# A change to a kernel

A Trainium2 kernel in Tile. Each change is traced through the code before it is run; then its result is given, and at the end why.

## The inputs

From the reference program:

~~~python
D_MODEL = 1024
BATCH = 1
SEQ = 256
DEPTH = 2
SSD_D_INNER = D_MODEL
SSD_HEADDIM = 64
SSD_HEADS = SSD_D_INNER // SSD_HEADDIM
SSD_GROUPS = 2
SSD_HPG = SSD_HEADS // SSD_GROUPS
SSD_STATE = 128
SSD_CONV = 4
SSD_CHUNK = 128
SSD_CONV_DIM = SSD_D_INNER + 2 * SSD_GROUPS * SSD_STATE
RET_HEADS = 4
RET_QK_DIM = 128
RET_HEAD_V = D_MODEL // RET_HEADS
RET_CHUNK = 128
ROPE_BASE = 10000.0
ATT_Q_HEADS = 16
ATT_KV_HEADS = 2
ATT_GROUP = ATT_Q_HEADS // ATT_KV_HEADS
ATT_HEAD_DIM = D_MODEL // ATT_Q_HEADS
WINDOW = 128
ATT_BLOCK = 128
REL_BUCKETS = 32
REL_MAX_EXACT = REL_BUCKETS // 2
REL_MAX_DIST = 128
N_BRANCH = 3
BRANCH_WIDTH = D_MODEL
D_FF = 2816
EPS = 1e-6
NEG = -1e30
IN_WIDTH = sum(IN_SPLIT_SIZES)
kernel_name = "hybrid_ssd_retention_swa_macaron"
~~~

The reference program's inputs, by name, type and shape:

~~~text
x: float32 [1, 256, 1024]
ffn1_pre_g: float32 [2, 1024]
ffn1_post_g: float32 [2, 1024]
w_ffn1_in: float32 [2, 1024, 5632]
w_ffn1_out: float32 [2, 2816, 1024]
mix_pre_g: float32 [2, 1024]
mix_post_g: float32 [2, 1024]
w_in: float32 [2, 1024, 10000]
conv_w: float32 [2, 4, 1536]
conv_b: float32 [2, 1536]
dt_bias: float32 [2, 16]
a_log: float32 [2, 16]
d_skip: float32 [2, 16]
ssd_norm_g: float32 [2, 1024]
ret_gn_g: float32 [2, 1024]
attn_sinks: float32 [2, 16]
rel_bias: float32 [32, 16]
b_gate: float32 [2, 3072]
w_branch: float32 [2, 3, 1024, 1024]
w_out: float32 [2, 1024, 1024]
ffn2_pre_g: float32 [2, 1024]
ffn2_post_g: float32 [2, 1024]
w_ffn2_in: float32 [2, 1024, 5632]
w_ffn2_out: float32 [2, 2816, 1024]
~~~

## The kernel

This version passes the check below. Parts that the changes do not touch are left out, as marked.

~~~python
import math
from contextlib import ExitStack
import numpy as np
import concourse.bass as bass
import concourse.tile as tile
from concourse import mybir
F32 = mybir.dt.float32
R = mybir.dt.float32r
AF = mybir.ActivationFunctionType
ALU = mybir.AluOpType
AX = mybir.AxisListType
P = 128
T = 256
NT = 2
D = 1024
DEPTH = 2
DFF = 2816
EPS = 1e-6
NEG = -1e30
KD = D // P
KF = DFF // P
NFC = DFF // 256
AK0, DT0, AQ0, RQ0, RK0 = 6672, 2560, 5648, 2576, 3088
RV0, RG0, XBC0, Z0, GATE0 = 3600, 4624, 1024, 0, 6928
WIN_COLS = [AQ0, AQ0 + 512, RQ0, RK0, RV0, XBC0, RV0 + 512, XBC0 + 512, RG0, XBC0 + 1024, RG0 + 512,
            GATE0 + 2 * D, GATE0 + 2 * D + 512, Z0, Z0 + 512,
            GATE0 + D, GATE0 + D + 512, GATE0, GATE0 + 512]
N4, N2, N1 = 17, 10, 6
DEBUG = 0
class Trunk:
    def __init__(self, ctx, tc, A, last=None):
        self.tc, self.nc, self.A = tc, tc.nc, A
        pool = lambda name, bufs, **k: ctx.enter_context(tc.tile_pool(name=name, bufs=bufs, **k))
        self.const = pool("const", 1)
        self.big = pool("big", 1)
        self.rawp = pool("raw", 4)
        self.hlp = pool("hl", 8)
        self.gp = pool("gain", 2)
        self.sm = pool("small", 3)
        self.dram = pool("dram", 1, space=bass.MemoryType.DRAM)
        self.acc = pool("acc", 5, space=bass.MemoryType.PSUM)
        self.pst = pool("pst", 3, space=bass.MemoryType.PSUM)
        self.gens = []
    def t4(self, shape, dtype=F32, name="t4"):
        return self.big.tile([P] + shape, dtype, tag="t4", name=name, bufs=N4)
    def t2(self, shape, dtype=F32, name="t2"):
        return self.big.tile([P] + shape, dtype, tag="t2", name=name, bufs=N2)
    def t1(self, shape, dtype=F32, name="t1"):
        return self.big.tile([P] + shape, dtype, tag="t1", name=name, bufs=N1)
    def split(self, hi, lo, src):
        nc = self.nc
        nc.scalar.copy(out=hi, in_=src)
        nc.vector.tensor_tensor(out=lo, in0=src, in1=hi.bitcast(F32), op=ALU.subtract)
    def units(self, w_ap, u, width=512, fine=False):
        nc = self.nc
        out = []
        for h in range(2):
            raw = self.rawp.tile([P, 2, width], F32, tag="raw", name="raw")
            nc.sync.dma_start(out=raw, in_=w_ap[2 * u + h].rearrange("p (k n) -> p k n", k=2))
            hl = self.hlp.tile([P, 2, 2, width], R, tag="hl", name="hl")
            if fine:
                for k in range(2):
                    self.split(hl[:, 0, k], hl[:, 1, k], raw[:, k])
            else:
                self.split(hl[:, 0], hl[:, 1], raw)
            out += [(hl[:, 0, k], hl[:, 1, k]) for k in range(2)]
        return out
    def mm3(self, ps, xh, xl, wh, wl, start, stop):
        mm = self.nc.tensor.matmul
        mm(ps, xh, wl, start=start, stop=False)
        mm(ps, xh, wh, start=False, stop=False)
        mm(ps, xl, wh, start=False, stop=stop)
    def gemm(self, xT, t, slots, width=512):
        ps = self.acc.tile([P, 512], F32, tag="acc", name="acc")
        n = len(slots)
        ts = slice(t * P, t * P + P)
        for k, (wh, wl) in enumerate(slots):
            x = xT[k // 2]
            self.mm3(ps[:, :width], x[:, k % 2, 0, ts], x[:, k % 2, 1, ts], wh, wl, k == 0, k == n - 1)
        return ps
    def gemmT(self, ps, xT, slots, c0):
        for k, (wh, wl) in enumerate(slots):
            x = xT[k // 2]
            cs = slice(c0, c0 + P)
            self.mm3(ps, wh[:, cs], wl[:, cs], x[:, k % 2, 0], x[:, k % 2, 1], k == 0, k == len(slots) - 1)
    def swiglu(self, a, b):
        nc = self.nc
        sl = self.t1([256], name="sl")
        nc.scalar.activation(out=sl, in_=a, func=AF.Silu)
        h = self.t1([256], name="h")
        nc.vector.tensor_tensor(out=h, in0=sl, in1=b, op=ALU.mult)
        return h
    def gain(self, name, l, off=0):
        g = self.gp.tile([P, D], F32, tag="gain", name="gain")
        self.nc.sync.dma_start(out=g, in_=self.A[name][l, off:off + D].partition_broadcast(P))
        return g
    def small(self, n=1, name="s"):
        return self.sm.tile([P, n], F32, tag=f"sm{n}_{name}", name=name)
    def rstd(self, ss, eps):
        nc = self.nc
        v = self.small(1, "v")
        nc.gpsimd.tensor_scalar(out=v, in0=ss[:, 0:1], scalar1=ss[:, 1:2], scalar2=eps, op0=ALU.add, op1=ALU.add)
        r = self.small(1, "r")
        nc.gpsimd.tensor_tensor(out=r, in0=v, in1=self.mhalf, op=ALU.pow)
        return r
    def sumsq(self, parts, scale):
        ss = self.small(2, "ss")
        for i, p in enumerate(parts):
            j = self.big.tile([P, 512], mybir.dt.bfloat16, tag="junk", bufs=1, name="junk")
            self.nc.scalar.activation(out=j, in_=p, func=AF.Square, scale=scale, accum_out=ss[:, i:i + 1])
        return ss
    def transposed(self, dst, src, t):
        nc = self.nc
        ts = slice(t * P, t * P + P)
        n = src.shape[-1] // P
        for q in range(0, n, 4):
            m = min(4, n - q)
            ps = self.pst.tile([P, 4, P], F32, tag="pst", name="pT")
            for j in range(m):
                nc.tensor.transpose(ps[:, j], src[:, (q + j) * P:(q + j + 1) * P], self.ident)
            for j in range(0, m, 2):
                d = dst[(q + j) // 2]
                self.split(d[:, :, 0, ts], d[:, :, 1, ts], ps[:, j:j + 2])
    def new_T(self, n, name):
        return [self.t4([2, 2, T], R, name) for _ in range(n)]
    def prenorm(self, xT, t, g):
        nc = self.nc
        x = self.x
        r = self.rstd(self.sumsq([x[:, t, 0:512], x[:, t, 512:1024]], 1.0 / 32), EPS)
        xn = self.t4([D], name="xn")
        for i in range(2):
            s = slice(512 * i, 512 * i + 512)
            nc.vector.scalar_tensor_tensor(out=xn[:, s], in0=x[:, t, s], scalar=r, in1=g[:, s],
                                           op0=ALU.mult, op1=ALU.mult)
        self.transposed(xT, xn, t)
    def postnorm(self, t, ps, g, scale, eps, out=False):
        nc = self.nc
        x = self.x
        yg = []
        for i in range(2):
            y = self.t2([512], name="yg")
            nc.vector.tensor_tensor(out=y, in0=ps[i], in1=g[:, 512 * i:512 * i + 512], op=ALU.mult)
            yg.append(y)
        r = self.rstd(self.sumsq(ps, scale / 32), eps)
        for i in range(2):
            s = slice(512 * i, 512 * i + 512)
            nc.vector.scalar_tensor_tensor(out=x[:, t, s], in0=yg[i], scalar=r, in1=x[:, t, s],
                                           op0=ALU.mult, op1=ALU.add)
            if out:
                nc.sync.dma_start(out=self.A["out"][0, t * P:t * P + P, s], in_=x[:, t, s])
    def pump(self):
        for g in list(self.gens):
            if next(g, "done") == "done":
                self.gens.remove(g)
    def finish(self, g):
        n = 0
        for r in g:
            assert r != "wait"
            n += 1
        if DEBUG:
            print("finish", n)
        if g in self.gens:
            self.gens.remove(g)
    def copy(self, out, in_):
        self.flip = not getattr(self, "flip", False)
        if self.flip:
            self.nc.scalar.copy(out=out, in_=in_)
        else:
            self.nc.vector.tensor_copy(out=out, in_=in_)
    def pbank(self, dtype=F32):
        return self.pst.tile([P, 4, P], dtype, tag="pst", name="pb")
    def setup(self):
        nc, A = self.nc, self.A
        self.ready = False
        self.first = None
        self.x = self.const.tile([P, NT, D], F32, name="x")
        self.load_x(0)
        self.mhalf = self.const.tile([P, 1], F32, name="mhalf")
        nc.gpsimd.memset(self.mhalf, -0.5)
        self.identr = self.const.tile([P, P], R, name="identr")
        ng = self.t1([P], name="ng")
        nc.sync.dma_start(out=ng, in_=A["c_ident"])
        nc.vector.tensor_copy(out=self.identr, in_=ng)
        self.ident = self.identr.bitcast(F32)
    def load_x(self, t):
        for i in range(2):
            s = slice(512 * i, 512 * i + 512)
            self.nc.sync.dma_start(out=self.x[:, t, s], in_=self.A["x"][0, t * P:t * P + P, s])
    def tables(self):
        nc, A = self.nc, self.A
        self.ready = True
        ld = lambda n, shape: self.const_load(n, shape)
        self.triur = self.const.tile([P, P], R, name="triur")
        ng = self.t1([P], name="ng")
        nc.sync.dma_start(out=ng, in_=A["c_triu"])
        nc.vector.tensor_copy(out=self.triur, in_=ng)
        self.triu = self.triur.bitcast(F32)
        self.ones = self.const.tile([P, 1], F32, name="ones")
        nc.gpsimd.memset(self.ones, 1.0)
        self.dmat = ld("c_dmat", [4, P])
        self.xi = ld("c_xi", [4, P])
        self.zeta = ld("c_zeta", [4])
        self.rope = ld("c_rope", [NT, 3, 64])
        self.revr = self.const.tile([P, P], R, name="revr")
        ng = self.t1([P], name="ng")
        nc.sync.dma_start(out=ng, in_=A["c_rev"])
        nc.vector.tensor_copy(out=self.revr, in_=ng)
        self.acs = [self.dram.tile([NT, 16, P], F32, name=f"acs{l}") for l in range(DEPTH)]
        oh = self.t4([384], name="oh")
        nc.sync.dma_start(out=oh[:32], in_=A["c_onehot"])
        rb = self.small(16, "rb")
        nc.sync.dma_start(out=rb[:32], in_=A["rel_bias"])
        nr = self.t4([384], name="nr")
        nc.sync.dma_start(out=nr[:16], in_=A["c_negrow"])
        ps = self.pst.tile([P, 512], F32, tag="pst", name="pb")
        nc.tensor.matmul(ps[:16, :384], rb[:32], oh[:32], start=True, stop=True)
        rows = self.t4([384], name="rows")
        nc.vector.tensor_tensor(out=rows[:16], in0=ps[:16, :384], in1=nr[:16], op=ALU.add)
        self.rows = self.dram.tile([16, 384], F32, name="rows")
        nc.sync.dma_start(out=self.rows, in_=rows[:16])
    def const_load(self, n, shape):
        t = self.const.tile([P] + shape, F32, name=n)
        self.nc.sync.dma_start(out=t, in_=self.A[n])
        return t
    def begin(self, gname, l):
        g = self.gain(gname, l)
        xT = self.new_T(4, "xT")
        return xT, lambda t: self.prenorm(xT, t, g)
    def ffn_out_slots(self, i, l):
        return sum((self.units(self.A[f"w_ffn{i}_out"][l], u, fine=u > 8) for u in range(11)), [])
    def close(self, order, gemm, gpost, scale, nxt):
        y = {}
        for n, t in order:
            y[t, n] = gemm(n, t)
            if n:
                self.postnorm(t, [y[t, 0], y[t, 1]], gpost, scale, 4 * EPS, nxt is None)
                if nxt:
                    nxt(t)
    def ffn(self, i, l, xT, nxt):
        nc, A = self.nc, self.A
        w = A[f"w_ffn{i}_in"][l]
        hT, slots = [], {}
        order = [(0, 0), (1, 0), (0, 1), (1, 1)] + [(c, t) for c in range(2, NFC) for t in range(NT)]
        for c, t in order:
            if c not in slots:
                slots[c] = self.units(w, 2 * c, fine=c < 2) + self.units(w, 2 * c + 1, fine=c < 2)
                hT += self.new_T(1, "hT")
            if self.first and c == 1:
                self.first = self.first() and None
            if c < 2:
                ps = self.gemm(xT, t, slots[c])
                h = self.swiglu(ps[:, 0:256], ps[:, 256:512])
                self.transposed(hT[c:c + 1], h, t)
            else:
                ps = self.acc.tile([P, 2, T], F32, tag="acc", name="acc")
                for j in range(2):
                    self.gemmT(ps[:, j], xT, slots[c], 256 * j + P * t)
                h = self.swiglu(ps[:, 0], ps[:, 1])
                self.split(hT[c][:, t, 0], hT[c][:, t, 1], h)
            if (c, t) == (2, 1) and not self.ready:
                self.tables()
        gpost = self.gain(f"ffn{i}_post_g", l)
        slots = self.ffn_out_slots(i, l)
        nxT, nx = nxt() if nxt else (None, None)
        self.close([(0, 0), (0, 1), (1, 0), (1, 1)],
                   lambda n, t: self.gemm(hT, t, slots[n * KF:n * KF + KF]), gpost, 2.0, nx)
        return nxT
    def bias_tile(self, h0):
        b = self.t4([4, 256], name="bias")
        src = bass.AP(self.rows.tensor, self.rows.offset + 384 * h0, [[1, P], [384, 4], [1, 256]])
        self.nc.sync.dma_start(out=b, in_=src)
        return b
    def att_kv(self, t, ps):
        nc, S = self.nc, self.S
        if t == 0:
            S["kT"] = self.t4([2, 2, T], R, "kT")
            S["av"] = self.t1([NT, P], name="av")
        k3 = ps[:, 0:P].rearrange("p (g d) -> p g d", g=2)
        kh = self.t1([2, 2, 64], R, name="kh")
        kl = self.t1([2, 2, 64], R, name="kl")
        for o in range(2):
            nc.scalar.copy(out=kh[:, :, o], in_=k3)
            nc.vector.tensor_tensor(out=kl[:, :, o], in0=k3, in1=kh[:, :, o].bitcast(F32), op=ALU.subtract)
        vn = self.t1([P], name="vn")
        nc.scalar.copy(out=vn, in_=ps[:, P:2 * P])
        pT = self.pbank()
        for g in range(2):
            for i, k in enumerate((kh, kl)):
                nc.tensor.matmul(pT[:, 2 * g + i], k[:, g].rearrange("p o d -> p (o d)"), self.revr,
                                 start=True, stop=True)
        self.copy(S["kT"][:, :, :, P - t * P:T - t * P], pT.rearrange("p (g o) n -> p g o n", g=2))
        pv = self.pbank()
        nc.tensor.matmul(pv[:, 0], self.revr.bitcast(F32), vn, start=True, stop=True)
        self.copy(S["av"][:, 1 - t], pv[:, 0])
    def att_q(self, g, t, ps):
        nc, S = self.nc, self.S
        ps = ps.rearrange("p (h d) -> p h d", h=8)
        qn = self.t4([8, 2, 64], R, "qn")
        nc.scalar.activation(out=qn[:, :, 0], in_=ps, func=AF.Copy, scale=0.125)
        nc.vector.scalar_tensor_tensor(out=qn[:, :, 1], in0=ps, scalar=0.125, in1=qn[:, :, 0].bitcast(F32),
                                       op0=ALU.mult, op1=ALU.subtract)
        q = self.t4([8, P], R, "qT")
        for h in range(0, 8, 4):
            pT = self.pbank(R)
            for j in range(4):
                nc.tensor.transpose(pT[:, j], qn[:, h + j].rearrange("p o d -> p (o d)"), self.identr)
            self.copy(q[:, h:h + 4], pT.bitcast(F32))
        S[f"aq{g}{t}"] = q
    def att(self, g):
        nc, S = self.nc, self.S
# ... lines 311 to 317 left out
        for hb in range(0, 8, 4):
            h0 = 8 * g + hb
            bias = self.bias_tile(h0)
            for t in range(NT):
# ... lines 322 to 326 left out
                for j in range(0, 4, 2):
                    pS = self.pst.tile([P, 2, 256], F32, tag="pst", name="pS")
# ... lines 329 to 362 left out
                po = self.pst.tile([P, 2, P], F32, tag="pst", name="po")
# ... lines 364 to 371 left out
    def rotate(self, key, t, ps):
        nc, S = self.nc, self.S
        ps = ps.rearrange("p (h o d) -> p h o d", h=4, o=2)
        a = self.t2([4, 2, 64], name="ra")
        b = self.t2([4, 2, 64], name="rb")
        cs = self.rope[:, t]
        nc.vector.tensor_tensor(out=a, in0=ps, in1=cs[:, 0].unsqueeze(1).unsqueeze(1).to_broadcast([P, 4, 2, 64]),
                                op=ALU.mult)
        for o in range(2):
            nc.vector.tensor_tensor(out=b[:, :, o], in0=ps[:, :, 1 - o],
                                    in1=cs[:, 1 + o].unsqueeze(1).to_broadcast([P, 4, 64]), op=ALU.mult)
        nc.vector.tensor_tensor(out=a, in0=a, in1=b, op=ALU.add)
        a = a.rearrange("p h o d -> p h (o d)")
        pT = self.pbank()
        for h in range(4):
            nc.tensor.transpose(pT[:, h], a[:, h], self.ident)
        q = S[f"{key}{t}"] = self.t2([4, P], name=key)
        self.copy(q, pT)
        if key == "rq" and t == 1:
            S["qx"] = self.t2([4, P], name="qx")
            nc.vector.tensor_tensor(out=S["qx"], in0=q, in1=self.xi, op=ALU.mult)
        if key == "rk" and t == 0:
            S["kz"] = self.t2([4, P], name="kz")
            nc.vector.tensor_tensor(out=S["kz"], in0=a, in1=self.zeta.unsqueeze(2).to_broadcast([P, 4, P]),
                                    op=ALU.mult)
    def ret(self):
        nc, S = self.nc, self.S
# ... lines 399 to 415 left out
        for h in range(0, 4, 2):
            pk = self.pst.tile([P, 2, 256], F32, tag="pst", name="pk")
# ... lines 418 to 422 left out
        for t in range(NT):
            y = self.t4([D], name="yret")
            for n in range(2):
# ... lines 426 to 428 left out
                po = self.pst.tile([P, 2, 256], F32, tag="pst", name="po")
# ... lines 430 to 446 left out
                for i in range(2):
                    h = 2 * n + i
                    tmp = self.t1([256], name="rt")
                    nc.vector.scalar_tensor_tensor(out=tmp, in0=po[:, i], scalar=mv[:, 2 * i:2 * i + 1],
                                                   in1=g[:, 256 * i:256 * i + 256], op0=ALU.subtract, op1=ALU.mult)
                    nc.scalar.activation(out=y[:, 256 * h:256 * h + 256], in_=tmp, func=AF.Copy,
                                         scale=r2[:, i:i + 1])
                yield
            S[f"y1{t}"] = y
    def silu2(self, ps, dtype=F32, name="gz"):
        nc = self.nc
        g = self.t2([512], name=name)
        nc.scalar.activation(out=g, in_=ps, func=AF.Tanh, scale=0.5)
        nc.vector.scalar_tensor_tensor(out=g, in0=g, scalar=1.0, in1=ps, op0=ALU.add, op1=ALU.mult)
        return g
    def decays(self, l, t, g):
        L = self.t4([8, P], name="L")
        a = self.acs[l]
        src = bass.AP(a.tensor, a.offset + (16 * t + 8 * g) * P, [[0, P], [1, 8 * P]])
        self.nc.sync.dma_start(out=L.rearrange("p h n -> p (h n)"), in_=src)
        return L
    def ssd_dt(self, l):
        nc, S = self.nc, self.S
        x = S["dt"]
        sm = lambda n: self.sm.tile([P, NT, 16], F32, tag="dt_" + n, bufs=1, name=n)
# ... lines 472 to 489 left out
        pa = self.pst.tile([P, NT, P], F32, tag="pst", name="pa")
# ... lines 491 to 495 left out
        pc = self.pst.tile([P, 512], F32, tag="pst", name="pc")
# ... lines 497 to 503 left out
        nc.vector.tensor_tensor(out=dx, in0=pc[:, 32:48], in1=nacs[:, 0], op=ALU.add)
        nc.scalar.activation(out=dx, in_=dx, func=AF.Exp)
        return dt, nacs, eo, dx
    def conv(self, i, ps):
        nc, S = self.nc, self.S
        for j in range(2):
            b = 2 * i + j
            if b % 4 == 0:
                c4 = self.t4([4, T], name="xc")
                S.setdefault("blk", []).extend(c4[:, n] for n in range(4))
            p = ps[:, j]
            w = self.cw[:, b]
            a = self.t1([T], name="ca")
            nc.scalar.activation(out=a, in_=p, func=AF.Identity, bias=w[:, 4:5], scale=w[:, 3:4])
            for d in (1, 2, 3):
                nc.vector.scalar_tensor_tensor(out=a[:, d:], in0=p[:, :T - d], scalar=w[:, 3 - d:4 - d],
                                               in1=a[:, d:], op0=ALU.mult, op1=ALU.add)
            th = self.t1([T], name="th")
            nc.scalar.activation(out=th, in_=a, func=AF.Tanh)
            nc.vector.scalar_tensor_tensor(out=S["blk"][b], in0=th, scalar=1.0, in1=a, op0=ALU.add, op1=ALU.mult)
        S[f"xbc{i}"] = True
    def ssd(self, l):
        nc, S = self.nc, self.S
# ... lines 527 to 535 left out
        for t in range(NT):
            for q in range(2):
                pp = self.pst.tile([P, 8, 64], F32, tag="pst", name="px")
# ... lines 539 to 547 left out
        B, C = blk[8:10], blk[10:12]
# ... lines 549 to 564 left out
        prev = self.t4([2, 512], name="prev")
        for g in range(2):
            ps = self.pst.tile([P, 512], F32, tag="pst", name="pp")
# ... lines 568 to 572 left out
        for t in range(NT):
            y = xsd[t].rearrange("p h d -> p (h d)")
            for g in range(2):
                L = nL
# ... lines 577 to 588 left out
                py = self.pst.tile([P, 8, 64], F32, tag="pst", name="py")
# ... lines 590 to 593 left out
                if t:
                    po = self.pst.tile([P, 8, 64], F32, tag="pst", name="po")
# ... lines 596 to 598 left out
                    nc.vector.tensor_tensor(out=tmp, in0=po,
                                            in1=eo[:, 8 * g:8 * g + 8].unsqueeze(2).to_broadcast([P, 8, 64]),
                                            op=ALU.mult)
                    nc.vector.tensor_tensor(out=ys, in0=ys, in1=tmp, op=ALU.add)
                while f"z{g}{t}" not in S:
                    yield "wait"
                ys = y[:, 512 * g:512 * g + 512]
                nc.vector.tensor_tensor(out=ys, in0=ys, in1=S.pop(f"z{g}{t}"), op=ALU.mult)
                yield
            r = self.rstd(self.sumsq([y[:, 0:512], y[:, 512:1024]], 1.0 / 32), 4 * EPS)
            for i in range(2):
                s = slice(512 * i, 512 * i + 512)
                nc.vector.scalar_tensor_tensor(out=y[:, s], in0=y[:, s], scalar=r, in1=self.gssd[:, s],
                                               op0=ALU.mult, op1=ALU.mult)
            S[f"y0{t}"] = y
            yield
    def mixer_consts(self, l):
        nc, A = self.nc, self.A
        c = lambda n, w: self.sm.tile([P] + w, F32, tag="mc_" + n, bufs=1, name=n)
        bc = lambda ap: ap.partition_broadcast(P)
        self.sink, self.ea, self.dsk, self.dtb = (c(n, [16]) for n in ("sink", "ea", "dsk", "dtb"))
        for t, n in ((self.sink, "attn_sinks"), (self.ea, "a_log"), (self.dsk, "d_skip"), (self.dtb, "dt_bias")):
            nc.sync.dma_start(out=t, in_=bc(A[n][l]))
        nc.scalar.activation(out=self.ea, in_=self.ea, func=AF.Exp)
        self.cw = c("cw", [12, 5])
        nc.sync.dma_start(out=self.cw, in_=A["w_conv"][l])
        nc.vector.tensor_scalar(out=self.cw, in0=self.cw, scalar1=0.5, scalar2=None, op0=ALU.mult)
    def mix(self, l, xT, nxt):
        nc, A = self.nc, self.A
        self.mixer_consts(l)
        gret = self.gain("ret_gn_g", l)
        self.gssd = self.gain("ssd_norm_g", l)
        S = self.S = {}
        att, ret, ssd = [self.att(g) for g in range(2)], [self.ret()], [self.ssd(l)]
        self.gens = att + ret + ssd
        W = lambda i: self.units(A["w_main"][l], 2 * i) + self.units(A["w_main"][l], 2 * i + 1)
        dtx = self.sm.tile([P, NT, 16], F32, tag="dt_x", bufs=1, name="dtx")
        skv = self.units(A["w_kvdt"][l], 0, 272) + self.units(A["w_kvdt"][l], 1, 272)
        def kvdt(t):
            ps = self.gemm(xT, t, skv, 272)
            nc.vector.tensor_tensor(out=dtx[:, t], in0=ps[:, 256:272], in1=self.dtb, op=ALU.add)
            self.att_kv(t, ps)
        def main(key, t, slots):
            ps = self.gemm(xT, t, slots)
            n = int(key[2]) if len(key) > 2 else 0
            if key[:2] == "aq":
                self.att_q(n, t, ps)
            elif key[:2] == "rv":
                if n == 0:
                    S[f"rv{t}"] = self.t4([D], name="rv")
                self.copy(S[f"rv{t}"][:, 512 * n:512 * n + 512], ps)
                S[f"rv{n}{t}"] = True
            elif key[:2] == "rg":
                g = self.silu2(ps)
                nc.vector.tensor_tensor(out=g, in0=g, in1=gret[:, 512 * n:512 * n + 512], op=ALU.mult)
                S[f"rg{n}{t}"] = g
            elif key[0] == "z":
                S[f"z{key[1]}{t}"] = self.silu2(ps)
            else:
                self.rotate(key, t, ps)
            self.pump()
        kvdt(0)
        s0 = W(0)
        main("aq0", 0, s0)
        kvdt(1)
        S["dt"] = dtx
        main("aq0", 1, s0)
        ci = 1
        for key in ("aq1", "rq", "rk", "rv0", "xbc0", "rv1", "xbc1", "rg0", "xbc2", "rg1"):
            slots = W(ci)
            ci += 1
            if key[0] == "x":
                c = int(key[3])
                for b in range(2):
                    ps = self.acc.tile([P, 2, T], F32, tag="acc", name="xbc")
# ... lines 674 to 680 left out
        acc = [self.t4([D], name="ysum") for t in range(NT)]
        ysT = self.new_T(4, "ysT")
        for m, gens in ((2, att), (1, ret), (0, ssd)):
# ... lines 684 to 691 left out
            for n in range(2):
                slots = W(ci)
                ci += 1
                for t in range(NT):
                    ps = self.gemm(xT, t, slots)
                    g = gate[n, t] = self.t2([512], name="gate")
                    nc.vector.tensor_tensor(out=g, in0=ps, in1=bg[:, 512 * n:512 * n + 512], op=ALU.add)
                    nc.scalar.activation(out=g, in_=g, func=AF.Tanh, scale=0.5)
                    self.pump()
                if n == 0:
# ... lines 702 to 711 left out
            for n, t in order:
# ... lines 713 to 722 left out
                self.pump()
        gpost = self.gain("mix_post_g", l)
        slots = sum((self.units(A["w_out"][l], u, fine=u > 1) for u in range(4)), [])
        nxT, nx = nxt() if nxt else (None, None)
        self.close([(0, 0), (1, 0), (0, 1), (1, 1)],
                   lambda n, t: self.gemm(ysT, t, slots[8 * n:8 * n + 8]), gpost, 1.0, nx)
        return nxT
def trunk(ctx, tc, A, stop=99):
    k = Trunk(ctx, tc, A)
    k.setup()
    xT, nx = k.begin("ffn1_pre_g", 0)
    nx(0)
    k.first = lambda: (k.load_x(1), nx(1))
    phases = []
    for l in range(DEPTH):
        phases += [(lambda l=l, **a: k.ffn(1, l, **a), "ffn1_pre_g", l), (lambda l=l, **a: k.mix(l, **a), "mix_pre_g", l),
                   (lambda l=l, **a: k.ffn(2, l, **a), "ffn2_pre_g", l)]
    phases = phases[:stop]
    for n, (f, _, _) in enumerate(phases):
        nxt = None
        if n + 1 < len(phases):
            nxt = lambda n=n: k.begin(*phases[n + 1][1:])
        xT = f(xT=xT, nxt=nxt)
def host(inputs):
    f = {n: np.asarray(v) for n, v in inputs.items()}
    out = {}
    def pack(w, width):
        return np.ascontiguousarray(w.reshape(DEPTH, -1, 2, P, width).transpose(0, 1, 3, 2, 4)).reshape(
            DEPTH, -1, P, 2 * width)
# ... lines 752 to 760 left out
    out["w_branch"] = pack(w, 512)
    w = f.pop("w_out").reshape(DEPTH, D, 2, 512).transpose(0, 2, 1, 3)
    out["w_out"] = pack(w, 512)
    cw = np.concatenate([f.pop("conv_w"), f.pop("conv_b")[:, None]], 1)
    out["w_conv"] = np.ascontiguousarray(cw.reshape(DEPTH, 5, 12, P).transpose(0, 3, 2, 1))
    out.update(f)
    out.update(consts())
    out["c_ident"] = np.eye(P, dtype=np.float32)
    return out
def consts():
    f = np.float32
    c = {}
    i = np.arange(P)
    c["c_triu"] = (i[:, None] <= i[None, :]).astype(f)
    c["c_rev"] = np.ascontiguousarray(np.eye(P, dtype=f)[::-1])
    lg = np.log(f(1) - np.exp2(f(-5) - np.arange(4, dtype=f))).astype(f)
    idx = i.astype(f)
    diff = idx[None, :] - idx[:, None]
    dm = np.where(diff[:, None] >= 0, np.exp(np.maximum(diff, 0)[:, None] * lg[None, :, None]), 0)
    c["c_dmat"] = np.ascontiguousarray((dm * f(P ** -0.5)).astype(f))
    xi = np.exp((idx + 1)[None, :] * lg[:, None]).astype(f)
    c["c_xi"] = np.ascontiguousarray(np.broadcast_to(xi, (P, 4, P)))
    c["c_zeta"] = np.exp((f(127) - idx)[:, None] * lg[None, :]).astype(f) * f(P ** -0.5)
    inv = (f(1) / (f(10000) ** (np.arange(0, P, 2, dtype=f) / f(P)))).astype(f)
    ang = np.arange(T, dtype=f)[:, None] * inv[None, :]
    cos, sin = np.cos(ang).astype(f), np.sin(ang).astype(f)
    c["c_rope"] = np.ascontiguousarray(np.stack([cos, -sin, sin], 1).reshape(NT, P, 3, 64).transpose(1, 0, 2, 3))
    oh, nr = np.zeros((32, 384), f), np.zeros((16, 384), f)
    for m in range(384):
        dist = m - 127
        if not 0 <= dist < P:
            nr[:, m] = NEG
        d = max(dist, 0)
        if d < 16:
            b = d
        else:
            b = 16 + int(np.int32(np.log(f(d) / f(16)).astype(f) / f(math.log(128 / 16)) * f(16)))
        oh[min(b, 31), m] = 1
    c["c_onehot"], c["c_negrow"] = oh, nr
    return c
def kernel(**inputs):
    import concourse.bacc as bacc
    from concourse.bass_utils import run_bass_kernel_spmd
    arrays = host(inputs)
    nc = bacc.Bacc("TRN2", target_bir_lowering=False, num_devices=1)
    A = {n: nc.dram_tensor(n, a.shape, mybir.dt.from_np(a.dtype), kind="ExternalInput").ap()
         for n, a in arrays.items()}
    A["out"] = nc.dram_tensor("out", (1, T, D), F32, kind="ExternalOutput").ap()
    with tile.TileContext(nc, schedule_with_timeline_sim=True) as tc:
        with ExitStack() as ctx:
            trunk(ctx, tc, A)
    return run_bass_kernel_spmd(nc, [arrays], core_ids=[0]).results[0]["out"]
~~~

## The check

Each version is built for the chip and then run in the instruction-level simulator with its race detector on. The run must end, and the outputs must be finite and agree with the reference within bounds. A version can fail by a data race, a semaphore race, a deadlock, NaN or inf, wrong values, a read of memory that it has not written, or a refusal by the build. The simulator fills memory that was never written with NaN and refuses most reads of bytes that still belong to an earlier tile. Tile gives a tile its slot at its first write; tiles of one tag take their slots in the order in which the code first writes them, while other ready work may be reordered; a deadlock over slots is found when the kernel is built.

## Change 1, to the kernel above

~~~diff
--- before.py
+++ after.py
@@ -26,6 +26,7 @@
             GATE0 + 2 * D, GATE0 + 2 * D + 512, Z0, Z0 + 512,
             GATE0 + D, GATE0 + D + 512, GATE0, GATE0 + 512]
 N4, N2, N1 = 17, 10, 6
+WARM = 10
 DEBUG = 0
 class Trunk:
     def __init__(self, ctx, tc, A, last=None):
@@ -33,7 +34,7 @@
         pool = lambda name, bufs, **k: ctx.enter_context(tc.tile_pool(name=name, bufs=bufs, **k))
         self.const = pool("const", 1)
         self.big = pool("big", 1)
-        self.rawp = pool("raw", 4)
+        self.rawp = pool("raw", 5)
         self.hlp = pool("hl", 8)
         self.gp = pool("gain", 2)
         self.sm = pool("small", 3)
@@ -67,28 +68,38 @@
         return out
     def mm3(self, ps, xh, xl, wh, wl, start, stop):
         mm = self.nc.tensor.matmul
-        mm(ps, xh, wl, start=start, stop=False)
-        mm(ps, xh, wh, start=False, stop=False)
-        mm(ps, xl, wh, start=False, stop=stop)
-    def gemm(self, xT, t, slots, width=512):
+        return (mm(ps, xh, wl, start=start, stop=False), mm(ps, xh, wh, start=False, stop=False),
+                mm(ps, xl, wh, start=False, stop=stop))
+    def after(self, ins, prev):
+        self.tc.add_manual_dep(ins.ins, prev.ins.name, mybir.DependencyInfo(
+            mybir.DependencyClass.NoSync, mybir.DependencyReason.DATA), reason="order")
+    def gemm(self, xT, t, slots, width=512, at=None, do=None):
         ps = self.acc.tile([P, 512], F32, tag="acc", name="acc")
         n = len(slots)
         ts = slice(t * P, t * P + P)
+        mid = []
         for k, (wh, wl) in enumerate(slots):
             x = xT[k // 2]
-            self.mm3(ps[:, :width], x[:, k % 2, 0, ts], x[:, k % 2, 1, ts], wh, wl, k == 0, k == n - 1)
+            if do and k == at:
+                mid = do()
+                for i in mid:
+                    self.after(i, m[2])
+            m = self.mm3(ps[:, :width], x[:, k % 2, 0, ts], x[:, k % 2, 1, ts], wh, wl, k == 0, k == n - 1)
+            for i in mid:
+                self.after(m[0], i)
+            mid = []
         return ps
     def gemmT(self, ps, xT, slots, c0):
         for k, (wh, wl) in enumerate(slots):
             x = xT[k // 2]
             cs = slice(c0, c0 + P)
             self.mm3(ps, wh[:, cs], wl[:, cs], x[:, k % 2, 0], x[:, k % 2, 1], k == 0, k == len(slots) - 1)
-    def swiglu(self, a, b):
+    def swiglu(self, a, b, r):
         nc = self.nc
         sl = self.t1([256], name="sl")
-        nc.scalar.activation(out=sl, in_=a, func=AF.Silu)
+        self.last_silu = nc.scalar.activation(out=sl, in_=a, func=AF.Silu, scale=r)
         h = self.t1([256], name="h")
-        nc.vector.tensor_tensor(out=h, in0=sl, in1=b, op=ALU.mult)
+        nc.vector.scalar_tensor_tensor(out=h, in0=b, scalar=r, in1=sl, op0=ALU.mult, op1=ALU.mult)
         return h
     def gain(self, name, l, off=0):
         g = self.gp.tile([P, D], F32, tag="gain", name="gain")
@@ -96,11 +107,11 @@
         return g
     def small(self, n=1, name="s"):
         return self.sm.tile([P, n], F32, tag=f"sm{n}_{name}", name=name)
-    def rstd(self, ss, eps):
+    def rstd(self, ss, eps, r=None):
         nc = self.nc
         v = self.small(1, "v")
         nc.gpsimd.tensor_scalar(out=v, in0=ss[:, 0:1], scalar1=ss[:, 1:2], scalar2=eps, op0=ALU.add, op1=ALU.add)
-        r = self.small(1, "r")
+        r = self.small(1, "r") if r is None else r
         nc.gpsimd.tensor_tensor(out=r, in0=v, in1=self.mhalf, op=ALU.pow)
         return r
     def sumsq(self, parts, scale):
@@ -123,25 +134,35 @@
                 self.split(d[:, :, 0, ts], d[:, :, 1, ts], ps[:, j:j + 2])
     def new_T(self, n, name):
         return [self.t4([2, 2, T], R, name) for _ in range(n)]
-    def prenorm(self, xT, t, g):
+    def prenorm(self, xT, t, g, r):
         nc = self.nc
         x = self.x
-        r = self.rstd(self.sumsq([x[:, t, 0:512], x[:, t, 512:1024]], 1.0 / 32), EPS)
-        xn = self.t4([D], name="xn")
-        for i in range(2):
-            s = slice(512 * i, 512 * i + 512)
-            nc.vector.scalar_tensor_tensor(out=xn[:, s], in0=x[:, t, s], scalar=r, in1=g[:, s],
-                                           op0=ALU.mult, op1=ALU.mult)
-        self.transposed(xT, xn, t)
-    def postnorm(self, t, ps, g, scale, eps, out=False):
+        ts = slice(t * P, t * P + P)
+        made = []
+        for q in range(0, KD, 4):
+            ps = self.pst.tile([P, 4, P], F32, tag="pst", name="pT")
+            for j in range(4):
+                made.append(nc.tensor.transpose(ps[:, j], x[:, t, (q + j) * P:(q + j + 1) * P], self.ident))
+            for j in range(4):
+                k = q + j
+                hi, lo = xT[k // 2][:, k % 2, 0, ts], xT[k // 2][:, k % 2, 1, ts]
+                last = nc.scalar.activation(out=hi, in_=ps[:, j], func=AF.Copy, scale=g[:, k:k + 1])
+                nc.vector.scalar_tensor_tensor(out=lo, in0=ps[:, j], scalar=g[:, k:k + 1], in1=hi.bitcast(F32),
+                                               op0=ALU.mult, op1=ALU.subtract)
+        with self.tc.issue_after(last.ins):
+            ss = self.sumsq([x[:, t, 0:512], x[:, t, 512:1024]], 1.0 / 32)
+        self.rstd(ss, EPS, r)
+        return made
+    def posthalf(self, i, ps, g, scale, ss):
+        y = self.t2([512], name="yg")
+        j = self.big.tile([P, 512], mybir.dt.bfloat16, tag="junk", bufs=1, name="junk")
+        self.nc.scalar.activation(out=j, in_=ps, func=AF.Square, scale=scale / 32, accum_out=ss[:, i:i + 1])
+        self.nc.vector.tensor_tensor(out=y, in0=ps, in1=g[:, 512 * i:512 * i + 512], op=ALU.mult)
+        return y
+    def postnorm(self, t, yg, ss, eps, out=False):
         nc = self.nc
         x = self.x
-        yg = []
-        for i in range(2):
-            y = self.t2([512], name="yg")
-            nc.vector.tensor_tensor(out=y, in0=ps[i], in1=g[:, 512 * i:512 * i + 512], op=ALU.mult)
-            yg.append(y)
-        r = self.rstd(self.sumsq(ps, scale / 32), eps)
+        r = self.rstd(ss, eps)
         for i in range(2):
             s = slice(512 * i, 512 * i + 512)
             nc.vector.scalar_tensor_tensor(out=x[:, t, s], in0=yg[i], scalar=r, in1=x[:, t, s],
@@ -171,15 +192,20 @@
         return self.pst.tile([P, 4, P], dtype, tag="pst", name="pb")
     def setup(self):
         nc, A = self.nc, self.A
-        self.ready = False
-        self.first = None
+        self.first = True
         self.x = self.const.tile([P, NT, D], F32, name="x")
         self.load_x(0)
         self.mhalf = self.const.tile([P, 1], F32, name="mhalf")
         nc.gpsimd.memset(self.mhalf, -0.5)
         self.identr = self.const.tile([P, P], R, name="identr")
         ng = self.t1([P], name="ng")
-        nc.sync.dma_start(out=ng, in_=A["c_ident"])
+        nc.scalar.dma_start(out=ng, in_=A["c_ident"])
+        warm = self.t2([512], R, "warm")
+        nc.vector.memset(warm.bitcast(F32), 0.0)
+        ps = self.acc.tile([P, 512], F32, tag="acc", name="acc")
+        for i in range(WARM):
+            nc.tensor.matmul(ps, warm[:, 0:P], warm, start=i == 0, stop=i == WARM - 1)
+        nc.scalar.activation(out=self.small(1, "w"), in_=self.mhalf, func=AF.Silu)
         nc.vector.tensor_copy(out=self.identr, in_=ng)
         self.ident = self.identr.bitcast(F32)
     def load_x(self, t):
@@ -188,7 +214,6 @@
             self.nc.sync.dma_start(out=self.x[:, t, s], in_=self.A["x"][0, t * P:t * P + P, s])
     def tables(self):
         nc, A = self.nc, self.A
-        self.ready = True
         ld = lambda n, shape: self.const_load(n, shape)
         self.triur = self.const.tile([P, P], R, name="triur")
         ng = self.t1([P], name="ng")
@@ -222,48 +247,49 @@
         t = self.const.tile([P] + shape, F32, name=n)
         self.nc.sync.dma_start(out=t, in_=self.A[n])
         return t
-    def begin(self, gname, l):
-        g = self.gain(gname, l)
+    def begin(self, gname, l, queue=None):
+        g = self.sm.tile([P, KD], F32, tag="pg", name="pg", bufs=2)
+        (queue or self.nc.sync).dma_start(out=g, in_=self.A[gname][l])
         xT = self.new_T(4, "xT")
-        return xT, lambda t: self.prenorm(xT, t, g)
+        r = [self.sm.tile([P, 1], F32, tag=f"pr{t}", name="pr", bufs=2) for t in range(NT)]
+        return (xT, r), lambda t: self.prenorm(xT, t, g, r[t])
     def ffn_out_slots(self, i, l):
         return sum((self.units(self.A[f"w_ffn{i}_out"][l], u, fine=u > 8) for u in range(11)), [])
-    def close(self, order, gemm, gpost, scale, nxt):
-        y = {}
+    def close(self, order, gemm, at, gpost, scale, nxt):
+        yg, ss = {}, [self.small(2, "ss") for t in range(NT)]
         for n, t in order:
-            y[t, n] = gemm(n, t)
+            last = (n, t) == (1, 1) and nxt
+            ps = gemm(n, t, at if last else None, (lambda: nxt(0)) if last else None)
+            yg[t, n] = self.posthalf(n, ps, gpost, scale, ss[t])
             if n:
-                self.postnorm(t, [y[t, 0], y[t, 1]], gpost, scale, 4 * EPS, nxt is None)
-                if nxt:
-                    nxt(t)
+                self.postnorm(t, [yg[t, 0], yg[t, 1]], ss[t], 4 * EPS, nxt is None)
+        self.second = (lambda: nxt(1)) if nxt else None
     def ffn(self, i, l, xT, nxt):
         nc, A = self.nc, self.A
+        xT, r = xT
         w = A[f"w_ffn{i}_in"][l]
         hT, slots = [], {}
         order = [(0, 0), (1, 0), (0, 1), (1, 1)] + [(c, t) for c in range(2, NFC) for t in range(NT)]
+        at, where = 2, (1, 0)
+        if self.first:
+            order[1:3] = [(0, 1), (1, 0)]
+            at, where = 5, (0, 0)
         for c, t in order:
             if c not in slots:
                 slots[c] = self.units(w, 2 * c, fine=c < 2) + self.units(w, 2 * c + 1, fine=c < 2)
                 hT += self.new_T(1, "hT")
-            if self.first and c == 1:
-                self.first = self.first() and None
-            if c < 2:
-                ps = self.gemm(xT, t, slots[c])
-                h = self.swiglu(ps[:, 0:256], ps[:, 256:512])
-                self.transposed(hT[c:c + 1], h, t)
-            else:
-                ps = self.acc.tile([P, 2, T], F32, tag="acc", name="acc")
-                for j in range(2):
-                    self.gemmT(ps[:, j], xT, slots[c], 256 * j + P * t)
-                h = self.swiglu(ps[:, 0], ps[:, 1])
-                self.split(hT[c][:, t, 0], hT[c][:, t, 1], h)
-            if (c, t) == (2, 1) and not self.ready:
+            ps = self.gemm(xT, t, slots[c], 512, at, self.second if (c, t) == where else None)
+            h = self.swiglu(ps[:, 0:256], ps[:, 256:512], r[t])
+            self.transposed(hT[c:c + 1], h, t)
+            if (c, t) == (2, 1) and self.first:
+                self.first = None
                 self.tables()
         gpost = self.gain(f"ffn{i}_post_g", l)
         slots = self.ffn_out_slots(i, l)
         nxT, nx = nxt() if nxt else (None, None)
         self.close([(0, 0), (0, 1), (1, 0), (1, 1)],
-                   lambda n, t: self.gemm(hT, t, slots[n * KF:n * KF + KF]), gpost, 2.0, nx)
+                   lambda n, t, at, do: self.gemm(hT, t, slots[n * KF:n * KF + KF], 512, at, do),
+                   KF - 4, gpost, 2.0, nx)
         return nxT
     def bias_tile(self, h0):
         b = self.t4([4, 256], name="bias")
@@ -278,11 +304,13 @@
         k3 = ps[:, 0:P].rearrange("p (g d) -> p g d", g=2)
         kh = self.t1([2, 2, 64], R, name="kh")
         kl = self.t1([2, 2, 64], R, name="kl")
+        r = S["r"][t]
         for o in range(2):
-            nc.scalar.copy(out=kh[:, :, o], in_=k3)
-            nc.vector.tensor_tensor(out=kl[:, :, o], in0=k3, in1=kh[:, :, o].bitcast(F32), op=ALU.subtract)
+            nc.scalar.activation(out=kh[:, :, o], in_=k3, func=AF.Copy, scale=r)
+            nc.vector.scalar_tensor_tensor(out=kl[:, :, o], in0=k3, scalar=r, in1=kh[:, :, o].bitcast(F32),
+                                           op0=ALU.mult, op1=ALU.subtract)
         vn = self.t1([P], name="vn")
-        nc.scalar.copy(out=vn, in_=ps[:, P:2 * P])
+        nc.scalar.activation(out=vn, in_=ps[:, P:2 * P], func=AF.Copy, scale=r)
         pT = self.pbank()
         for g in range(2):
             for i, k in enumerate((kh, kl)):
@@ -296,8 +324,9 @@
         nc, S = self.nc, self.S
         ps = ps.rearrange("p (h d) -> p h d", h=8)
         qn = self.t4([8, 2, 64], R, "qn")
-        nc.scalar.activation(out=qn[:, :, 0], in_=ps, func=AF.Copy, scale=0.125)
-        nc.vector.scalar_tensor_tensor(out=qn[:, :, 1], in0=ps, scalar=0.125, in1=qn[:, :, 0].bitcast(F32),
+        r = S["r8"][t]
+        nc.scalar.activation(out=qn[:, :, 0], in_=ps, func=AF.Copy, scale=r)
+        nc.vector.scalar_tensor_tensor(out=qn[:, :, 1], in0=ps, scalar=r, in1=qn[:, :, 0].bitcast(F32),
                                        op0=ALU.mult, op1=ALU.subtract)
         q = self.t4([8, P], R, "qT")
         for h in range(0, 8, 4):
@@ -375,11 +404,15 @@
         a = self.t2([4, 2, 64], name="ra")
         b = self.t2([4, 2, 64], name="rb")
         cs = self.rope[:, t]
-        nc.vector.tensor_tensor(out=a, in0=ps, in1=cs[:, 0].unsqueeze(1).unsqueeze(1).to_broadcast([P, 4, 2, 64]),
-                                op=ALU.mult)
+        r = S["r"][t]
+        nc.vector.scalar_tensor_tensor(out=a.rearrange("p h o d -> p (h o) d"),
+                                       in0=ps.rearrange("p h o d -> p (h o) d"), scalar=r,
+                                       in1=cs[:, 0].unsqueeze(1).to_broadcast([P, 8, 64]),
+                                       op0=ALU.mult, op1=ALU.mult)
         for o in range(2):
-            nc.vector.tensor_tensor(out=b[:, :, o], in0=ps[:, :, 1 - o],
-                                    in1=cs[:, 1 + o].unsqueeze(1).to_broadcast([P, 4, 64]), op=ALU.mult)
+            nc.vector.scalar_tensor_tensor(out=b[:, :, o], in0=ps[:, :, 1 - o], scalar=r,
+                                           in1=cs[:, 1 + o].unsqueeze(1).to_broadcast([P, 4, 64]),
+                                           op0=ALU.mult, op1=ALU.mult)
         nc.vector.tensor_tensor(out=a, in0=a, in1=b, op=ALU.add)
         a = a.rearrange("p h o d -> p h (o d)")
         pT = self.pbank()
@@ -453,10 +486,10 @@
                                          scale=r2[:, i:i + 1])
                 yield
             S[f"y1{t}"] = y
-    def silu2(self, ps, dtype=F32, name="gz"):
+    def silu2(self, ps, rh, name="gz"):
         nc = self.nc
         g = self.t2([512], name=name)
-        nc.scalar.activation(out=g, in_=ps, func=AF.Tanh, scale=0.5)
+        nc.scalar.activation(out=g, in_=ps, func=AF.Tanh, scale=rh)
         nc.vector.scalar_tensor_tensor(out=g, in0=g, scalar=1.0, in1=ps, op0=ALU.add, op1=ALU.mult)
         return g
     def decays(self, l, t, g):
@@ -506,12 +539,14 @@
         return dt, nacs, eo, dx
     def conv(self, i, ps):
         nc, S = self.nc, self.S
+        pr = self.t2([2, T], name="pr")
+        nc.vector.tensor_tensor(out=pr, in0=ps, in1=S["rT"].unsqueeze(1).to_broadcast([P, 2, T]), op=ALU.mult)
         for j in range(2):
             b = 2 * i + j
             if b % 4 == 0:
                 c4 = self.t4([4, T], name="xc")
                 S.setdefault("blk", []).extend(c4[:, n] for n in range(4))
-            p = ps[:, j]
+            p = pr[:, j]
             w = self.cw[:, b]
             a = self.t1([T], name="ca")
             nc.scalar.activation(out=a, in_=p, func=AF.Identity, bias=w[:, 4:5], scale=w[:, 3:4])
@@ -603,7 +638,8 @@
                 while f"z{g}{t}" not in S:
                     yield "wait"
                 ys = y[:, 512 * g:512 * g + 512]
-                nc.vector.tensor_tensor(out=ys, in0=ys, in1=S.pop(f"z{g}{t}"), op=ALU.mult)
+                nc.vector.scalar_tensor_tensor(out=ys, in0=S.pop(f"z{g}{t}"), scalar=S["r"][t], in1=ys,
+                                               op0=ALU.mult, op1=ALU.mult)
                 yield
             r = self.rstd(self.sumsq([y[:, 0:512], y[:, 512:1024]], 1.0 / 32), 4 * EPS)
             for i in range(2):
@@ -619,7 +655,7 @@
         self.sink, self.ea, self.dsk, self.dtb = (c(n, [16]) for n in ("sink", "ea", "dsk", "dtb"))
         for t, n in ((self.sink, "attn_sinks"), (self.ea, "a_log"), (self.dsk, "d_skip"), (self.dtb, "dt_bias")):
             nc.sync.dma_start(out=t, in_=bc(A[n][l]))
-        nc.scalar.activation(out=self.ea, in_=self.ea, func=AF.Exp)
+        self.after(nc.scalar.activation(out=self.ea, in_=self.ea, func=AF.Exp), self.last_silu)
         self.cw = c("cw", [12, 5])
         nc.sync.dma_start(out=self.cw, in_=A["w_conv"][l])
         nc.vector.tensor_scalar(out=self.cw, in0=self.cw, scalar1=0.5, scalar2=None, op0=ALU.mult)
@@ -628,7 +664,13 @@
         self.mixer_consts(l)
         gret = self.gain("ret_gn_g", l)
         self.gssd = self.gain("ssd_norm_g", l)
-        S = self.S = {}
+        xT, r = xT
+        S = self.S = {"r": r}
+        r8, rh = ([self.small(1, f"{n}{t}") for t in range(NT)] for n in ("r8", "rh"))
+        for t in range(NT):
+            for o, c in ((r8, 0.125), (rh, 0.5)):
+                nc.gpsimd.tensor_scalar(out=o[t], in0=r[t], scalar1=c, scalar2=None, op0=ALU.mult)
+        S["r8"] = r8
         att, ret, ssd = [self.att(g) for g in range(2)], [self.ret()], [self.ssd(l)]
         self.gens = att + ret + ssd
         W = lambda i: self.units(A["w_main"][l], 2 * i) + self.units(A["w_main"][l], 2 * i + 1)
@@ -636,32 +678,43 @@
         skv = self.units(A["w_kvdt"][l], 0, 272) + self.units(A["w_kvdt"][l], 1, 272)
         def kvdt(t):
             ps = self.gemm(xT, t, skv, 272)
-            nc.vector.tensor_tensor(out=dtx[:, t], in0=ps[:, 256:272], in1=self.dtb, op=ALU.add)
+            nc.vector.scalar_tensor_tensor(out=dtx[:, t], in0=ps[:, 256:272], scalar=r[t], in1=self.dtb,
+                                           op0=ALU.mult, op1=ALU.add)
             self.att_kv(t, ps)
-        def main(key, t, slots):
-            ps = self.gemm(xT, t, slots)
+        def main(key, t, slots, at=None, do=None):
+            ps = self.gemm(xT, t, slots, 512, at, do)
             n = int(key[2]) if len(key) > 2 else 0
             if key[:2] == "aq":
                 self.att_q(n, t, ps)
             elif key[:2] == "rv":
                 if n == 0:
                     S[f"rv{t}"] = self.t4([D], name="rv")
-                self.copy(S[f"rv{t}"][:, 512 * n:512 * n + 512], ps)
+                o = S[f"rv{t}"][:, 512 * n:512 * n + 512]
+                if n:
+                    nc.scalar.activation(out=o, in_=ps, func=AF.Copy, scale=r[t])
+                else:
+                    nc.vector.tensor_scalar(out=o, in0=ps, scalar1=r[t], scalar2=None, op0=ALU.mult)
                 S[f"rv{n}{t}"] = True
             elif key[:2] == "rg":
-                g = self.silu2(ps)
-                nc.vector.tensor_tensor(out=g, in0=g, in1=gret[:, 512 * n:512 * n + 512], op=ALU.mult)
+                g = self.silu2(ps, rh[t])
+                nc.vector.scalar_tensor_tensor(out=g, in0=g, scalar=r[t], in1=gret[:, 512 * n:512 * n + 512],
+                                               op0=ALU.mult, op1=ALU.mult)
                 S[f"rg{n}{t}"] = g
             elif key[0] == "z":
-                S[f"z{key[1]}{t}"] = self.silu2(ps)
+                S[f"z{key[1]}{t}"] = self.silu2(ps, rh[t])
             else:
                 self.rotate(key, t, ps)
             self.pump()
         kvdt(0)
         s0 = W(0)
-        main("aq0", 0, s0)
+        main("aq0", 0, s0, 5, self.second)
         kvdt(1)
         S["dt"] = dtx
+        pr = self.pbank()
+        for t in range(NT):
+            nc.tensor.transpose(pr[:, t], r[t].to_broadcast([P, P]), self.ident)
+        S["rT"] = self.sm.tile([P, T], F32, tag="rT", bufs=1, name="rT")
+        self.copy(S["rT"], pr[:, 0:2].rearrange("p t n -> p (t n)"))
         main("aq0", 1, s0)
         ci = 1
         for key in ("aq1", "rq", "rk", "rv0", "xbc0", "rv1", "xbc1", "rg0", "xbc2", "rg1"):
@@ -695,7 +748,8 @@
                 for t in range(NT):
                     ps = self.gemm(xT, t, slots)
                     g = gate[n, t] = self.t2([512], name="gate")
-                    nc.vector.tensor_tensor(out=g, in0=ps, in1=bg[:, 512 * n:512 * n + 512], op=ALU.add)
+                    nc.vector.scalar_tensor_tensor(out=g, in0=ps, scalar=r[t], in1=bg[:, 512 * n:512 * n + 512],
+                                                   op0=ALU.mult, op1=ALU.add)
                     nc.scalar.activation(out=g, in_=g, func=AF.Tanh, scale=0.5)
                     self.pump()
                 if n == 0:
@@ -725,14 +779,18 @@
         slots = sum((self.units(A["w_out"][l], u, fine=u > 1) for u in range(4)), [])
         nxT, nx = nxt() if nxt else (None, None)
         self.close([(0, 0), (1, 0), (0, 1), (1, 1)],
-                   lambda n, t: self.gemm(ysT, t, slots[8 * n:8 * n + 8]), gpost, 1.0, nx)
+                   lambda n, t, at, do: self.gemm(ysT, t, slots[8 * n:8 * n + 8], 512, at, do),
+                   3, gpost, 1.0, nx)
         return nxT
 def trunk(ctx, tc, A, stop=99):
     k = Trunk(ctx, tc, A)
     k.setup()
-    xT, nx = k.begin("ffn1_pre_g", 0)
+    xT, nx = k.begin("ffn1_pre_g", 0, tc.nc.scalar)
     nx(0)
-    k.first = lambda: (k.load_x(1), nx(1))
+    def second():
+        k.load_x(1)
+        return nx(1)
+    k.second = second
     phases = []
     for l in range(DEPTH):
         phases += [(lambda l=l, **a: k.ffn(1, l, **a), "ffn1_pre_g", l), (lambda l=l, **a: k.mix(l, **a), "mix_pre_g", l),
@@ -763,6 +821,8 @@
     out["w_out"] = pack(w, 512)
     cw = np.concatenate([f.pop("conv_w"), f.pop("conv_b")[:, None]], 1)
     out["w_conv"] = np.ascontiguousarray(cw.reshape(DEPTH, 5, 12, P).transpose(0, 3, 2, 1))
+    for n in ("ffn1_pre_g", "mix_pre_g", "ffn2_pre_g"):
+        out[n] = np.ascontiguousarray(f.pop(n).reshape(DEPTH, KD, P).transpose(0, 2, 1))
     out.update(f)
     out.update(consts())
     out["c_ident"] = np.eye(P, dtype=np.float32)
~~~

### Trace

1. The hunks, in the diff's order.
- `WARM = 10`; `raw` goes from 4 to 5 bufs of 4096 bytes.
- `mm3` returns its three matmuls; `after` adds a NoSync edge; `gemm` gains `at`/`do`, which run extra PE work between two k steps.
- `swiglu` and `rstd` take `r`: the normalisation factor is applied after the gemm.
- `prenorm` transposes raw `x` into two `pst` banks, scales by `g` of shape [P, 8], writes `xT`, then writes `r`.
- `posthalf`/`postnorm`: `yg` (t2), `junk`, `ss` split per half.
- `setup`: warm-up matmuls on a t2 tile and one `acc` bank, a Silu on `mhalf`, identity load on the scalar queue.
- `begin`: tags `pg`, `pr0`, `pr1`, two bufs each. `close`: `nxt(0)` inside the last gemm, `nxt(1)` stored in `self.second`.
- `ffn`: gemm for all chunks, `second` at a chosen k.
- `att_kv`, `att_q`, `rotate`, `silu2`, `conv`, ssd gate, `mix`: `r`, `r8`, `rh`, `rT` scalings; `mixer_consts`: its Exp is put `after` `self.last_silu`.
- `trunk` and `host`: new second closure, gains repacked to [DEPTH, P, 8].

2. Space, in bytes per partition. t4 is 17 × 4096 = 69632, t2 is 10 × 2048 = 20480, t1 is 6 × 1024 = 6144, junk 1024: 97280. `raw` is 20480, `hl` is 8 × 8192 = 65536, `gain` 8192. The constants are x 8192, three matrices 1536, dmat and xi 4096, rope 1536 and about 96 of small ones: 15456. The sum is 206944, against about 212992 usable, so about 6048 are left for `small`. Its new tags cost rT 1024 and roughly 700 more. The rest of `small` lies partly in omitted lines of `ssd_dt`, `ret` and `att`, so the total cannot be formed.

3. Does `warm` read only written bytes? `nc.vector.memset(warm.bitcast(F32), 0.0)` covers [P, 512]; the matmuls read `warm[:, 0:P]` and `warm`, both inside. Ten matmuls form one group, `start=i == 0`, in one 2 KiB bank. The Silu reads `mhalf`, already set. Whether the builder objects to float32r bytes written through an F32 view cannot be decided from these lines.

4. Is the algebra of the deferred factor right? swiglu gives Silu(r·a)·(r·b). `silu2` gives (tanh(rh·ps)+1)·ps with rh = r/2; `rg` then multiplies by r and `z` receives r in ssd. `att_q` uses r8 = r/8 for both hi and lo. The dt, gate, k and v lines each multiply ps by `r[t]`. `conv` multiplies by `rT`, whose 256 columns are tokens, matching [P, 2, T]. The values agree provided that each factor is present when read.

5. `gemm` indices. `W` gives 2 units × 4 = 8 slots, so `at` of 2, 3 and 5 is reached; `KF - 4` = 18 of 22 is reached. At k = 18 in the last close gemm, `mid = do()` returns 8 transposes, each after `m[2]` of k = 17, and the next `m[0]` follows all 8. `at` is never 0 with a `do`, so `m` exists. The edges follow program order, which gives no cycle.

6. Can the `pst` or t4 slots stall in `close`? `nxt(0)` needs x[:, 0], updated by postnorm(0) after gemm (1, 0), which precedes (1, 1) in both orders. It needs two of three `pst` banks, whose earlier tiles are drained by ACT and DVE. For t4 in ffn, 11 hT plus 4 new xT make 15 of 17, the old xT being finished after (10, 1). `ss` holds at most ss0, ss1 and the prenorm one: 3 of 3. This closes.

7. When is `r[1]` written, in ffn? `begin` makes `r[0]` and `r[1]` without writing them. `self.rstd(ss, EPS, r)` in `prenorm` is the only writer. `r[0]` comes with `nxt(0)` and `r[1]` with `nxt(1)`, that is `self.second`. In the first ffn the order is (0,0), (0,1), …, with second at k = 5 of (0,0), so `swiglu(..., r[t])` for (0,1) comes after it. In later ffns the order is (0,0), (1,0), (0,1) with second at k = 2 of (1,0), again before t = 1. The xT halves of t = 1 follow the same timing. Closed for ffn.

8. The same question in `mix`. The close of ffn1 ran only `nxt(0)` and left `self.second = (lambda: nxt(1)) if nxt else None`. On entry to `mix`, `r[0]` is written and `r[1]` is not. Then come:
`r8, rh = ([self.small(1, f"{n}{t}") for t in range(NT)] for n in ("r8", "rh"))`
`nc.gpsimd.tensor_scalar(out=o[t], in0=r[t], scalar1=c, scalar2=None, op0=ALU.mult)`
The loop runs t = 0 and t = 1. The trip t = 0 reads the written `r[0]`. The trip t = 1 reads `r[1]` twice, for `r8[1]` and `rh[1]`. The call that writes it, `main("aq0", 0, s0, 5, self.second)`, comes after this loop, after `skv` and after `kvdt(0)`.

9. Could anything put the write first? Dependencies are recorded as instructions are traced; at the read there is no earlier writer of this tile. The later rstd write is a write after that read, so the tracked order keeps the read in front. `prenorm` for t = 1 is not called anywhere earlier: `close` passes only `nxt(0)` as `do`. The tile has had no first write, hence no slot of its own when it is read; in layer 0 tag `pr1` has been written only through ffn1's tile, so the other of its two slots has never been written. No printed line closes the suspicion.

10. The consequence: `r8[1]` would scale aq0 and aq1 at t = 1, and `rh[1]` the rg and z tanh at t = 1. The bad read itself comes before any of these uses and happens on every schedule.

11. Remaining places. The `rT` transposes read `r[t].to_broadcast([P, P])` after `main("aq0", 0, …)`, so `r[1]` is written by then. `kvdt(1)` also follows second. `kvdt(0)` uses only `r[0]`. `after(Exp, self.last_silu)` has a Silu from the preceding ffn. `self.second` in `mix` is read before its own `close` resets it. These close.

12. Weighing: the certain fault is the read of the unwritten `r[1]` in the r8/rh loop at the first `mix`. The float32r warm-up view and the `small` space are only open questions. If the read were let through, NaN would follow in the t = 1 scores, but the unwritten read is met first. The forecast is a failure by a read of memory that was never written.

Verdict before the run: it reads memory that it has not written, or goes out of bounds (chance of passing: 4 in 100).

### Result

The version read memory that it had not written, or went out of bounds.

~~~text
RuntimeError: Attempt to read data for sbuf tensor pr_1337 (id: 234) accessed memory that's uninitialized
~~~

## Trying a fix

Step 8 of the trace found this fault. The tile `pr_1337` in the message bears the name `pr` that `begin` gives its factors, and fits `r[1]`, read by the `r8`/`rh` loop before `self.second` has run. The t = 1 factors must be formed after that call.

~~~diff
--- before.py
+++ after.py
@@ -668,7 +668,8 @@
         S = self.S = {"r": r}
         r8, rh = ([self.small(1, f"{n}{t}") for t in range(NT)] for n in ("r8", "rh"))
-        for t in range(NT):
+        def scales(t):
             for o, c in ((r8, 0.125), (rh, 0.5)):
                 nc.gpsimd.tensor_scalar(out=o[t], in0=r[t], scalar1=c, scalar2=None, op0=ALU.mult)
+        scales(0)
         S["r8"] = r8
         att, ret, ssd = [self.att(g) for g in range(2)], [self.ret()], [self.ssd(l)]
@@ -709,4 +710,5 @@
         s0 = W(0)
         main("aq0", 0, s0, 5, self.second)
+        scales(1)
         kvdt(1)
         S["dt"] = dtx
~~~

`scales(0)` reads `r[0]`, written by `nxt(0)`, and serves `aq0` at t = 0. `scales(1)` follows the write of `r[1]` and precedes `aq0` at t = 1 and every use of `rh[1]`. No tile or instruction is added, so space is unchanged. The remaining risk is a slot order in left-out lines, or wrong values or a race that the early stop hid; both seem small. Chance of passing: 86 in 100.

The patched version passed the check.

The run confirms that the unwritten read is gone and that no second fault lay behind it in the check; the patched version was not run on a chip. The patch cures the fault: the t = 1 factors are now computed from a written `r[1]`. It gives up no part of the change. `scales(1)` could as well stand after `kvdt(1)`, just before `main("aq0", 1, s0)`, since `kvdt` uses neither factor.

## Why change 1 failed

The rule comes from the code and the check: a read traced before the tile's first write is not ordered after that write. A chip would be harmed too (not run): by the code, the t = 1 queries and the tanh inputs of the `rg` and `z` gates would be scaled from stale bytes. Before change 1, `prenorm` consumed its factor itself and both halves ran in the `close` before `mix`.

The trace in hindsight. Step 8 decided it, with the sole writer found in step 7. The counts of steps 2, 5 and 6 hold: 206944 bytes with about 6048 left, 8 transposes placed between k = 17 and k = 18, 15 of 17 t4 slots. The runs settle two doubts left open: the float32r warm-up view of step 3 and the space of step 2. The first failure was a read fault during simulation, so the build had accepted both, and the patched version keeps both and passes. Step 2 rested in part on left-out lines, as it stated. No second fault was named, and the run showed none.

To carry over. When a change defers part of a producer to a later callback, list every reader that needs what the callback writes, and check that each is traced after the call; loops over all halves at the top of the next phase deserve a separate trip for the deferred half.
